# A change to a kernel

A Trainium2 kernel in raw Bass. Each change is traced through the code before it is run; then its result is given, and at the end why.

## The inputs

From the reference program:

~~~python
D_MODEL = 1024
BATCH = 1
SEQ = 512
DEPTH = 1
N_MIXERS = 2
D_RNN = 1280
LRU_BLOCKS = 16
LRU_BLOCK_W = D_RNN // LRU_BLOCKS
CONV_W = 4
LRU_C = 8.0
N_HEADS = 16
N_KV_HEADS = 4
HEAD_DIM = 64
GROUP = N_HEADS // N_KV_HEADS
WINDOW = 128
ATT_BLOCK = WINDOW
Q_DIM = N_HEADS * HEAD_DIM
KV_DIM = N_KV_HEADS * HEAD_DIM
QKV_DIM = Q_DIM + 2 * KV_DIM
N_GROUPS = 4
EXPERTS_PER_GROUP = 8
N_EXPERTS = N_GROUPS * EXPERTS_PER_GROUP
TOP_K = 2
D_EXPERT = 512
MOE_BLOCK = 128
ALPHA = (2 * DEPTH) ** 0.25
BETA = (8 * DEPTH) ** -0.25
LN_EPS = 1e-5
N_REC_LAYERS = (DEPTH + N_MIXERS - 1) // N_MIXERS
N_ATT_LAYERS = DEPTH // N_MIXERS
DEPTH_2 = 2
FOURIER_WIDTH = 512
FOURIER_GROUP = FOURIER_WIDTH // N_GROUPS
CONV_WIDTH = 512
CONV_K = 3
POOL_WIDTH = 512
POOL_GROUP = POOL_WIDTH // N_GROUPS
POOL_WINDOWS = (2, 4, 8, 16)
OUT_GROUP = D_MODEL // N_GROUPS
N_BRANCHES = 3
D_FF = 2816
EPS = 1e-6
OFF_F = 0
OFF_B = OFF_F + FOURIER_WIDTH
OFF_C = OFF_B + CONV_WIDTH
def setup_inputs(seed=0):
    out = dict(first_inputs(seed))
    for name, value in second_inputs(seed + 1).items():
        if name != "x":
            out[name + "_2"] = value
    return out
def setup_inputs(seed=0):
    import zlib
    import numpy as np
    out = dict(_drawn_inputs(seed))
    spreads = {}
    factors = {'rec_b_r': 25.311,
     'rec_b_i': 22.874,
     'moe_b_group': 5.355,
     'moe_b_expert': 4.321,
     'g_ffn1_2': 4.136,
     'pool_scale_2': 22.042,
     'g_ffn2_2': 34.131,
     'g_final_2': 22.911,
     'g_mix_2': 3.591}
    for name, (base, spread) in spreads.items():
        noise = np.random.default_rng([zlib.crc32(name.encode()), seed]).standard_normal(out[name].shape)
        drawn = base * np.exp(spread * noise) if base else spread * noise
        out[name] = __import__('jax').numpy.asarray(drawn.astype(out[name].dtype))
    for name, factor in factors.items():
        out[name] = (out[name] * factor).astype(out[name].dtype)
    return out
~~~

## The kernel

This version passes the check below. Parts that the changes do not touch are left out, as marked.

~~~python
from contextlib import ExitStack
import concourse.bass as bass
from concourse import mybir
F32 = mybir.dt.float32
F32R = mybir.dt.float32r
BF16 = mybir.dt.bfloat16
U32 = mybir.dt.uint32
ALU = mybir.AluOpType
ACT = mybir.ActivationFunctionType
AX_X = mybir.AxisListType.X
P = 128
T = 512
D = 1024
TT = T // P
# ... lines 15 to 20 left out
NG = 4
EPG = 8
NE = NG * EPG
# ... lines 24 to 32 left out
FIRST = P // 2
NPAIR = NE // 2
EXTRA = 2 * T // (FIRST + 1)
FULL = -(-(T - FIRST) // P)
NBLK = NPAIR + EXTRA
# ... lines 38 to 55 left out
C_IOTA = C_UPPER + P
C_GRANK = C_IOTA + P
C_ERANK = C_GRANK + TT * NG
C_EPAIR = C_ERANK + TT * NE
C_EROW = C_EPAIR + TT * NE
C_SLOT = C_EROW + TT * NE
C_REST = C_SLOT + 2 * TT
C_ROW4 = C_REST + 2 * TT
C_EDGE = C_ROW4 + 1
NCONST = C_EDGE + 32
N_COS = T // 2 + 2
DFT_CHUNKS = [(0, [(0, T, 0), (1, N_COS, 0)]),
# ... lines 68 to 73 left out
HALVES = 2
# ... lines 75 to 87 left out
def weight_table(io):
# ... lines 89 to 103 left out
        for pair, name in ((n, "moe1"), (n, "moe3"), (n - 1, "moe2")):
# ... lines 105 to 108 left out
    for l in range(LAYERS):
        for i, name in ((2 * l, "a"), (2 * l + 1, "b")):
# ... lines 111 to 124 left out
            if name == "a":
                def column(c):
                    put(("win", l, c), (0, io["w_in"][l, c], W))
                def dft(n):
                    col, kts = DFT_CHUNKS[n]
# ... lines 130 to 153 left out
    owner, total, slot, landed, before = {}, [0] * NRAW + [16] * 4 + [0] * (NMORE + NOVER + NTOP + NLATE - 4), [], [], []
# ... lines 155 to 180 left out
def bank_table():
    uses, turn = [], [0]
    def use(key, name, count, b=None):
        if b is None:
            b = turn[0] % RING
            turn[0] += 1
        uses.append((key, b, name, count))
# ... lines 188 to 195 left out
    for tt in range(TT):
        for half in range(2):
            use(("turn", tt, half), *(("x1t", 8 * tt + 4 * half + 4) if (tt, half) != (TT - 1, 1) else ("x1v", 1)))
    use("lgt", "lgc", 2)
    for tt in range(TT):
        for half in range(2):
# ... lines 202 to 206 left out
    for n in range(NPAIR + 1):
# ... lines 208 to 212 left out
        if n < NPAIR:
            use(("up", n, 1), "hd", n + 1, 1)
            if n + 1 < NPAIR:
                use(("xt", n + 1, 0), "xea", n + 2, 3)
                use(("xt", n + 1, 1), "xev", n + 2, 4)
        if n >= 1:
# ... lines 219 to 225 stand in the diff
        use(("cb", NPAIR - 1, i), *(("cba", 2 * TT * (NPAIR - 1) + i + 1) if i < TT else ("cbc", i - TT + 1)),
            (0, 1, 4, 2, 3, 7, 5, 6)[i])
    for n in range(DT):
        use(("fin", n), "fta", n + 1, (0, 1, 4, 5, 2, 3, 6, 2)[n])
# ... lines 230 to 276 left out
    place, last = {}, {}
    for key, b, name, count in uses:
        place[key] = (b, last.get(b))
# ... lines 280 to 286 left out
def build(nc, io):
    with ExitStack() as ctx:
# ... lines 289 to 295 left out
        bank = [ctx.enter_context(nc.psum_tensor(f"bank{i}", [P, 512], F32)) for i in range(8)]
# ... lines 297 to 302 left out
        consts = sb("consts", [P, NCONST])
        ones = sb("ones", [P, P])
        sb("pad_ones", [P, 104])
        with ExitStack() as first:
            x_tok = sb("x_tok", [P, TT, D], into=first)
# ... lines 308 to 322 left out
            with ExitStack() as moe:
# ... lines 324 to 333 left out
                place = sb("place", [P, 8, 2 * TT], into=moe)
                oneh = sb("oneh", [P, 2 * TT, P], BF16, moe)
                blkh = sb("blkh", [P, 2 * TT, NBLK], into=moe)
                numb = sb("numb", [P, 2, 2 * TT, NBLK], BF16, moe)
                tabs = sb("tabs", [P, 4, NBLK], into=moe)
                gidx = sb("gidx", [P, NBLK], U32, moe)
# ... lines 340 to 347 left out
                with ExitStack():
                    with ExitStack() as router:
                        x1T = sb("x1T", [P, DT, T], into=router)
                        rt = sb("rt", [P, 16, TT, NE], into=router)
                    with ExitStack() as branch_only:
                        xe = sb("xe", [P, 2, D], into=branch_only)
                        xeT = sb("xeT", [P, 2, D], into=branch_only)
# ... lines 355 to 360 left out
                        numg = sb("numg", [P, 2 * TT, 3, NBLK], BF16, branch_only)
# ... lines 362 to 386 left out
        with ExitStack() as mix:
# ... lines 388 to 390 left out
            pc_lo = sb("pc_lo", [P, 6, T], F32R, mix)
            pf_hi = sb("pf_hi", [P, 4, T], F32R, mix)
            pf_lo = sb("pf_lo", [P, 4, T], F32R, mix)
            tmp = sb("tmp", [P, 4, T], into=mix)
# ... lines 395 to 400 stand in the diff
            if n < PAIR_C:
                return g_hi[:, n - PAIR_A, :], g_lo[:, n - PAIR_A, :]
            if n < PAIR_C + 6:
                return pc_hi[:, n - PAIR_C, :], pc_lo[:, n - PAIR_C, :]
# ... lines 405 to 407 left out
        x1_dram = nc.dram_tensor("x1_rows", (T, D), F32, kind="Internal").ap()
# ... lines 409 to 412 left out
        iota = consts[:, C_IOTA:C_IOTA + P]
        def par(name, k=0):
            c = PCOL[name] + k
            return params[:, c:c + 1]
        loads, load_at, blocks, at = weight_table(io)
        slot, landed, before = slot_table(loads)
# ... lines 419 to 424 left out
        def bank_of(key):
            return bank[bank_place[key][0]]
# ... lines 427 to 463 left out
        def expert_done(name, e, v):
            return s["mu"], load_at[name, e, v] - N_REC + 1
# ... lines 466 to 529 left out
        def tensor_program(e):
# ... lines 531 to 534 left out
            def free_bank(key):
                b, last = bank_place[key]
                if last is not None:
                    e.wait_ge(s[last[0]], last[1])
                return bank[b]
# ... lines 540 to 547 left out
            def spin(n, b=7):
                for _ in range(n):
                    e.matmul(bank[b][:, 0:P], ones[:, :], ones[:, :], start=True, stop=True)
# ... lines 551 to 593 left out
            def turn(tt):
                e.wait_ge(s["xn"], tt + 1)
                for half in range(2):
                    b = free_bank(("turn", tt, half))
                    transpose4(lambda n: x_tok[:, tt, (4 * half + n) * P:(4 * half + n + 1) * P], b).then_inc(s["turn"], 1)
# ... lines 599 to 601 left out
            e.wait_ge(s["par"], 32)
# ... lines 603 to 621 left out
            e.wait_ge(s["lgc"], 1)
# ... lines 623 to 627 left out
            for tt in range(TT):
                for half in range(2):
                    b = free_bank(("back", tt, half))
                    transpose4(lambda n: x1T[:, 4 * half + n, tt * P:(tt + 1) * P], b).then_inc(s["turn"], 1)
            b = free_bank("rank")
            e.wait_ge(s["idx"], 1)
            for tt in range(TT + 1):
                o = b[:, tt * NE:(tt + 1) * NE]
                terms = [(ones_b[:, :], a) for a in range(min(tt, TT))] + ([(upper_b[:, :], tt)] if tt < TT else [])
# ... lines 637 to 648 stand in the diff
                    b = free_bank(("xt", n, half))
                    if half == 0:
                        e.wait_ge(s_gather[n % 2], 16 * (n // 2 + 1))
                    transpose4(lambda q: xe[:, n % 2, (4 * half + q) * P:(4 * half + q + 1) * P], b).then_inc(s["xtn"], 1)
# ... lines 653 to 656 left out
            def up(n):
                for m, name in enumerate(("moe1", "moe3")):
                    b = free_bank(("up", n, m))
                    for v in range(HALVES):
                        w = [unit(name, 2 * n + h, v) for h in range(2)]
                        if m == 0 and v == 0:
                            e.wait_ge(s["xea"], n + 1)
                            e.wait_ge(s["xev"], n + 1)
# ... lines 665 to 689 left out
            def down(n):
                bs = [free_bank(("dn", n, half)) for half in range(2)]
                e.wait_ge(s["htc"], n + 1)
                for v in range(HALVES):
                    w = [unit("moe2", 2 * n + h, v) for h in range(2)]
                    for kk in range(2):
                        q = 2 * v + kk
                        for half, b in enumerate(bs):
                            for h in range(2):
                                o = h * FIRST
                                f = e.matmul(b[o:o + FIRST, :], hT[:, n % 2, q * P + o:q * P + o + FIRST],
                                             w[h][:, kk * W + half * T:kk * W + half * T + T], start=q == 0, stop=q == FET - 1)
                                if kk == 1 and half == 1:
                                    f.then_inc(s["mu"], 1)
# ... lines 704 to 711 stand in the diff
                f.then_inc(s["tbm"], 1)
            spin(16)
            x_turn(0)
            for n in range(NPAIR + 1):
                if n == 2:
                    e.wait_ge(s["cntok"], 1)
                    more = e.value_load(cnt[0:1, 0:1], min_val=0, max_val=EXTRA)
# ... lines 719 to 729 left out
            with e.If(more != 0):
                e.wait_ge(s["cba"], 2 * TT * NPAIR - TT)
                e.wait_ge(s["cbc"], TT)
                for x in range(EXTRA):
                    e.wait_ge(s["b_rows"], 16 * (x + 1))
                    if x >= 1:
                        e.wait_ge(s["b_act"], 6 * x)
# ... lines 737 to 740 left out
                    e.wait_ge(s["b_act"], 6 * x + 2)
# ... lines 742 to 750 left out
                    transpose4(lambda q: hd[:, 0, q * P:(q + 1) * P], bank[4]).then_inc(s["b_pe"], 1)
                    e.wait_ge(s["b_act"], 6 * x + 4)
# ... lines 753 to 758 left out
                    for i in range(2 * TT):
                        tt, half = combined(0)[i]
                        e.wait_ge(s["b_dve"], 12 * x + half + 3)
                        if half:
                            e.wait_ge(s["b_act"], 6 * x + 6)
# ... lines 764 to 767 left out
                e.wait_ge(s["b_dve"], 12 * EXTRA + 6 * TT)
# ... lines 769 to 939 left out
            def mixers(l):
# ... lines 941 to 957 left out
                def time_spectra():
                    bs = [free_bank(("tm", l, g)) for g in range(4)]
                    for n, (_, kts) in enumerate(DFT_CHUNKS):
                        hi, lo = weights(("dft_s", l, n))
                        for g in range(4):
                            col = 0
# ... lines 964 to 1072 left out
        def scalar_program(e):
            made = [0]
            def high(c):
                while made[0] <= min(c, NCH - 1):
# ... lines 1077 to 1089 left out
                    e.activation(split_of(k)[0], source_of(k), ACT.Copy).then_inc(s["hi"], 1)
# ... lines 1091 to 1095 left out
            e.dma_start(params[:, :], io["params"]).then_inc(s["par"], 16)
            e.dma_start(consts[:, :], io["consts"]).then_inc(s["par"], 16)
            for k in range(DT):
                if k % 2 == 0:
                    e.wait_ge(s_xt[k // 2], 16)
                e.activation(x_hi[:, k, :], hs[:, k, :], ACT.Copy).then_inc(s["xhi"], 1)
            c8, minus_c8 = lamw[:, 7, :], lamw[:, 0, :]
            def recur(j):
# ... lines 1104 to 1107 left out
                e.activation(rg[:, r, :], bank_of(("r", j))[:, :], ACT.Sigmoid, bias=par("b_r", j)).then_inc(s["sg"], 1)
# ... lines 1109 to 1111 left out
                e.activation(ig[:, r, :], bank_of(("i", j))[:, :], ACT.Sigmoid, bias=par("b_i", j)).then_inc(s["sg"], 1)
# ... lines 1113 to 1117 left out
                e.activation(th[:, r, :], rg[:, r, :], ACT.Tanh, scale=c8[:, j:j + 1]).then_inc(s["th"], 1)
                e.activation(av[:, r, :], rg[:, r, :], ACT.Exp, scale=minus_c8[:, j:j + 1]).then_inc(s["av"], 1)
# ... lines 1120 to 1122 left out
            def split_y(j):
# ... lines 1124 to 1126 left out
                e.activation(x_hi[:, (DT + j) % RT, :], hs[:, j, :], ACT.Copy).then_inc(s["yhi"], 1)
            for j in range(RT):
# ... lines 1129 to 1134 left out
                e.activation(xrp[:, j % 2, CONV_W - 1:], bank_of(("in", j))[:, :], ACT.Copy).then_inc(s["xr"], 1)
                if j == 0:
                    e.dma_start(bd[:, :, :], io["bd"]).then_inc(s["bd"], 16)
                    e.dma_start(x_tok[:, :, :], io["x"]).then_inc(s["xin"], 16)
                    e.wait_ge(s["par"], 32)
                    e.activation(lamw[:, 0, :], params[:, PCOL["lam"]:PCOL["lam"] + RT], ACT.Abs).then_inc(s["spa"], 1)
                    e.wait_ge(s["spa"], 1)
                    e.activation(lamw[:, 1, :], lamw[:, 0, :], ACT.Exp, scale=-1.0).then_inc(s["spa"], 1)
# ... lines 1143 to 1167 left out
            def turned(tt, half):
                e.wait_ge(s["turn"], 2 * tt + half + 1)
                b = bank_of(("turn", tt, half))
                for n in range(4):
                    k = 4 * half + n
                    e.activation(x1T[:, k, tt * P:(tt + 1) * P], b[:, n * P:(n + 1) * P], ACT.Identity,
                                 scale=par("ln_g", k), bias=par("ln_b", k)).then_inc(s["x1t"], 1)
# ... lines 1175 to 1181 left out
            turned(1, 1)
            turned(2, 0)
            turned(2, 1)
            turned(3, 0)
# ... lines 1186 to 1195 stand in the diff
            e.activation(sm[:, 8, :], sm[:, 7, :], ACT.Exp).then_inc(s["gex"], 1)
            def x_turn(n):
# ... lines 1198 to 1204 stand in the diff
                    e.wait_ge(s["hd"], n - 1)
                e.activation(sil[:, n % 2, :], bank_of(("up", n, 0))[:, :], ACT.Silu).then_inc(s["sil"], 1)
                if n + 1 < NPAIR:
                    x_turn(n + 1)
            def h_turn(n):
                e.wait_ge(s["htn"], n + 1)
                if n >= 2:
                    e.wait_ge(*expert_done("moe2", 2 * n - 3, HALVES - 1))
# ... lines 1213 to 1219 stand in the diff
                    if half:
                        e.wait_ge(*expert_done("moe2", 2 * n + 1, HALVES - 1))
                    e.activation(ye_hi[:, 0, half * T:(half + 1) * T], bank_of(("dn", n, half))[:, :], ACT.Copy,
                                 scale=gtab[:, n:n + 1]).then_inc(s["yea"], 1)
            x_turn(0)
            for n in range(NPAIR + 1):
                if n < NPAIR:
# ... lines 1227 to 1235 left out
            e.wait_ge(s["xtn"], 2 * NPAIR)
            for q in range(TT):
                e.wait_ge(s["cbm"], 2 * TT * (NPAIR - 1) + TT + q + 1)
# ... lines 1239 to 1252 left out
            normed(1)
            normed(2)
            deviation_of(3)
            with e.If(more != 0):
# ... lines 1257 to 1263 stand in the diff
                    e.activation(hT[:, 0, :], bank[4][:, :], ACT.Copy).then_inc(s["b_act"], 1)
                    e.wait_ge(s["b_pe"], 23 * x + 15)
                    for half in range(2):
                        e.activation(ye_hi[:, 0, half * T:(half + 1) * T], bank[5 + half][:, :], ACT.Copy,
                                     scale=gtab[:, NPAIR + x:NPAIR + x + 1]).then_inc(s["b_act"], 1)
                for tt in range(TT):
                    e.wait_ge(s["b_dve"], 12 * EXTRA + 4 * tt + 4)
                    e.activation(st[:, tt, 15:16], st[:, tt, 14:15], ACT.Sqrt).then_inc(s["b_act"], 1)
                e.wait_ge(s["b_dve"], 12 * EXTRA + 6 * TT)
# ... lines 1273 to 1282 left out
            def finish(p, n, name, count):
                j = TILES[n]
                e.wait_ge(s[name], count)
# ... lines 1286 to 1288 left out
                if not FORMS[p]:
                    e.activation(xg_hi[:, j, :], xT[:, j, :], ACT.Copy, scale=par(*GAINS[p][j])).then_inc(s["xgh"], 1)
# ... lines 1291 to 1294 left out
                if n % 2 == 0:
                    e.wait_ge(s["xgf"], f + 1)
                    e.activation(xf_hi[:, k, 0:HALF], t[:, 0, 0:HALF], ACT.Copy, scale=-1.0).then_inc(s["xgh"], 1)
# ... lines 1298 to 1300 left out
                e.activation(xf_hi[:, k, HALF:3 * HALF], t[:, 1, :], ACT.Copy).then_inc(s["xgh"], 1)
                e.wait_ge(s["xgf"], f + 5)
                e.activation(xf_hi[:, k, 3 * HALF:5 * HALF], t[:, 2, :], ACT.Copy).then_inc(s["xgh"], 1)
                e.wait_ge(s["xgf"], f + 6)
                e.activation(xf_hi[:, k, 5 * HALF:7 * HALF], t[:, 3, :], ACT.Copy).then_inc(s["xgh"], 1)
                square(p, n)
            def stream(n):
                if n < DT:
                    j = TILES[n]
                    e.wait_ge(s["fin"], n + 1)
                    e.activation(xT[:, j, :], bank_of(("fin", n))[:, :], ACT.Identity,
                                 scale=par("ln_g", DT + j), bias=par("ln_b", DT + j)).then_inc(s["fta"], 1)
            def first_high(k, form, of, width):
                t = ft[:, k % 2, :, :].rearrange("p a n -> p (a n)")
                e.wait_ge(s["xgf"], 6 * k + (1, 3, 5, 6)[of])
                e.activation(xf_hi[:, k, form * HALF:form * HALF + width], t[:, of * T:of * T + width], ACT.Copy,
                             scale=1.0 if of else -1.0).then_inc(s["xgh"], 1)
# ... lines 1318 to 1333 left out
            def split(g, src):
                e.activation(pair_of(g)[0], src, ACT.Copy).then_inc(s["ghi"], 1)
# ... lines 1336 to 1339 left out
            def up_split(n):
                j = n % UP
                for h in range(2):
                    e.wait_ge(s["mm"], 2 * n + 1 + h)
                    e.activation(g_hi[:, hidden(j) + 2 * h, :], vv[:, n % UP % 2, h, :], ACT.Copy).then_inc(s["ghi"], 1)
            def take(n, key, step, which):
                for m in range(2):
# ... lines 1347 to 1349 left out
                    e.activation(snap[:, m, which, :], bank_of((key, n, m))[:, 0:HALF], ACT.Copy).then_inc(s["snap"], 1)
            def high_e(n):
                for m in range(2):
# ... lines 1353 to 1356 left out
                    e.activation(e_hi[:, m, :], up_raw(i, j, m, 0)[:, T:W], ACT.Copy).then_inc(s["ehi"], 1)
# ... lines 1358 to 1392 left out
            def mixers(l):
# ... lines 1394 to 1420 left out
                for r in range(8):
                    e.wait_ge(*((s["tsm"], 7 * l + r + 1) if r < 7 else released(at["dft_c", l])))
                    e.activation(pair_of(PAIR_A + r)[0], bank_of(("ts", l, r))[:, :], ACT.Copy).then_inc(s["ahi"], 1)
# ... lines 1424 to 1431 left out
                for g in range(4):
# ... lines 1433 to 1438 left out
                    e.activation(tmp[:, q, :], bank_of(("tm", l, g))[:, :], ACT.Copy).then_inc(s["tmc"], 1)
# ... lines 1440 to 1470 left out
        def pool_program(e):
            made = [0]
            def weights(c):
                while made[0] <= min(c + LOOK, N_REC - 1):
                    k = made[0]
                    if on_pool(k):
                        hi, lo = split_of(k)
                        e.wait_ge(s["hi"], k + 1)
                        e.tensor_tensor(lo, raw_of(k), hi.bitcast(F32), ALU.subtract).then_inc(s["lo_pool"], 1)
# ... lines 1480 to 1524 left out
            def gather(n):
                if n == 0:
                    e.wait_ge(s["idx"], 3)
                    e.wait_ge(s["rows"], 1)
                    e.wait_ge(s["x1d"], 16 * TT)
                if n >= 2:
                    e.wait_ge(s["xtn"], 2 * n - 2)
# ... lines 1532 to 1541 stand in the diff
                gather(n)
            e.wait_ge(s["cntok"], 1)
            more = e.value_load(cnt[0:1, 0:1], min_val=0, max_val=EXTRA)
            gather(NPAIR - 1)
            e.wait_ge(s["cba"], 2 * TT * (NPAIR - 1))
            for q in range(TT):
                x = x_tok[:, TT // 2 + q // 2, q % 2 * T:q % 2 * T + T]
                e.wait_ge(s["cbc"], q + 1)
                e.tensor_tensor(x, x, xe[:, q // 2, q % 2 * T:q % 2 * T + T], ALU.add).then_inc(s["cbp"], 1)
            def first_low(key):
                c = at[key]
                hi, lo = split_of(c)
                e.wait_ge(s["hi"], c + 1)
                e.tensor_tensor(lo, source_of(c), hi.bitcast(F32), ALU.subtract).then_inc(s["lo_pool"], 1)
            first_low(("AB", 0, 0, 0))
# ... lines 1557 to 1562 stand in the diff
                for x in range(EXTRA):
                    if x >= 1:
                        e.wait_ge(s["b_pe"], 23 * x - 21)
                    e.indirect_dma_start(
                        xe[:, 0, :], None, x1_dram, bass.IndirectOffsetOnAxis(ap=gidx[:, NPAIR + x:NPAIR + x + 1], axis=0),
                        bounds_check=T - 1, oob_is_err=False).then_inc(s["b_rows"], 16)
                    for n, (name, q) in enumerate([("moe1", q) for q in range(4)] + [("moe3", q) for q in range(4)]
# ... lines 1570 to 1572 left out
                        e.indirect_dma_start(
                            o_raw, None, io[name + "_rows"], bass.IndirectOffsetOnAxis(ap=widx[:, x, q:q + 1], axis=0),
                            bounds_check=NE * P * 4 - 1, oob_is_err=False).then_inc(s["b_weight"], 16)
                e.wait_ge(s["b_dve"], 12 * EXTRA + 6 * TT)
# ... lines 1577 to 1652 left out
        def vector_program(e):
            made = [0]
            def low(c):
                while made[0] <= min(c, NCH - 1):
                    k = made[0]
                    if not on_pool(k):
                        hi, lo = split_of(k)
                        e.wait_ge(s["hi"], k + 1)
                        e.tensor_tensor(lo, source_of(k), hi.bitcast(F32), ALU.subtract).then_inc(s["lo"], 1)
# ... lines 1662 to 1706 left out
            def split_y(j):
                y = (DT + j) % RT
                e.wait_ge(s["yhi"], j + 1)
                e.tensor_tensor(x_lo[:, y, :], hs[:, j, :], x_hi[:, y, :].bitcast(F32), ALU.subtract).then_inc(s["ylo"], 1)
# ... lines 1711 to 1743 left out
            for tt in range(TT + 1):
# ... lines 1745 to 1755 left out
                if tt >= 1:
# ... lines 1757 to 1760 left out
                    e.tensor_scalar(x_tok[:, a, :], x_tok[:, a, :], st[:, a, 12:13], st[:, a, 16:17],
                                    ALU.subtract, ALU.mult).then_inc(s["xn"], 1)
# ... lines 1763 to 1771 left out
            e.tensor_scalar(lgT[:, :], bank[7][0:NG + NE, :], br[:, :], None, ALU.add).then_inc(s["lgc"], 1)
            e.wait_ge(s["lgm"], TT + 1)
            e.tensor_copy(lg[:, :, :], bank_of("lgt")[:, 0:TT * (NG + NE)].rearrange("p (a n) -> p a n", a=TT)) \
                .then_inc(s["lgc"], 1)
            e.wait_ge(s["lgc"], 2)
# ... lines 1777 to 1788 left out
            def step(op):
                steps[0] += 1
                op.then_inc(s["rtc"], 1)
                e.wait_ge(s["rtc"], steps[0])
# ... lines 1793 to 1800 left out
            def largest(vals, value, onehot, scratch):
# ... lines 1802 to 1805 left out
                step(e.tensor_tensor(onehot, scratch, wide(S(4)), ALU.is_equal))
            largest(Rt(6), S(5), Rt(7), Rt(0))
            step(e.scalar_tensor_tensor(
                rt[:, 9, :, :].rearrange("p a n -> p (a n)"), rt[:, 7, :, :].rearrange("p a n -> p (a n)"),
                -4.0 * BIG, rt[:, 6, :, :].rearrange("p a n -> p (a n)"), ALU.mult, ALU.add))
            largest(Rt(9), S(6), Rt(8), Rt(0))
# ... lines 1812 to 1818 stand in the diff
            counts = rt[:, 12, 0, :]
            C = lambda n: rt[:, 12, n, :]
            D_ = lambda n: rt[:, 13, n, :]
            step(e.tensor_scalar(C(1), counts, float(FIRST), None, ALU.is_gt))
            for m in range(1, FULL):
                step(e.scalar_tensor_tensor(C(1), counts, float(FIRST + m * P), C(1), ALU.is_gt, ALU.add))
# ... lines 1825 to 1834 stand in the diff
            step(e.tensor_reduce(RANK, pair, AX_X, ALU.add))
            step(e.tensor_tensor(flat(rt[:, 0:2, :, :]), flat(pick), both(epair), ALU.mult))
            step(e.tensor_reduce(PAIR, pair, AX_X, ALU.add))
            step(e.tensor_tensor(flat(rt[:, 0:2, :, :]), flat(pick), both(erow), ALU.mult))
# ... lines 1839 to 1844 stand in the diff
            step(e.scalar_tensor_tensor(RANK, BLOCK, -float(P), RANK, ALU.mult, ALU.add))
            step(e.tensor_tensor(RANK, RANK, ROW, ALU.add))
            step(e.tensor_scalar(ROW, ROW, -1.0, float(FIRST), ALU.mult, ALU.add))
            step(e.scalar_tensor_tensor(ROW, BLOCK, 0.5, ROW, ALU.is_gt, ALU.mult))
            step(e.tensor_tensor(RANK, RANK, ROW, ALU.add))
            step(e.scalar_tensor_tensor(START, START, float(NPAIR - 1), BLOCK, ALU.add, ALU.add))
# ... lines 1851 to 1853 left out
            step(e.tensor_tensor(
                oneh[:, :, :], iota.unsqueeze(1).to_broadcast([P, 2 * TT, P]),
                place[:, 0, :].unsqueeze(2).to_broadcast([P, 2 * TT, P]), ALU.is_equal))
            step(e.tensor_tensor(
# ... lines 1858 to 1875 stand in the diff
            step(e.tensor_scalar(S(9), S(8), 1.0, None, ALU.add))
            step(e.reciprocal(S(10), S(9)))
            step(e.tensor_tensor(S(11), S(10), S(3), ALU.mult))
            e.tensor_tensor(S(12), S(11), S(8), ALU.mult).then_inc(s["gat"], 1)
            e.tensor_copy(cnt[:, :], C(3)[:, NE - 1:NE]).then_inc(s["cntok"], 1)
            earlier = rt[:, 5:9, :, :].rearrange("p k a n -> p (k a) n")[:, 0:EXTRA, :]
            step(e.tensor_tensor(earlier, C(3).unsqueeze(1).to_broadcast([P, EXTRA, NE]),
                                 iota[:, 0:EXTRA].unsqueeze(2).to_broadcast([P, EXTRA, NE]), ALU.is_le))
            step(e.tensor_reduce(wix[:, :, 0], earlier, AX_X, ALU.add))
# ... lines 1885 to 1895 stand in the diff
                    e.wait_ge(s["rows"], TT + 1)
                elif i == 0:
                    e.wait_ge(s["cba"], 2 * TT * n)
                e.wait_ge(s["cbm"], 2 * TT * n + i + 1)
                x = x_tok[:, tt, half * T:(half + 1) * T]
                e.tensor_tensor(x, x, bank_of(("cb", n, i))[:, :], ALU.add).then_inc(s["cba"], 1)
            def slots(n, col):
                e.tensor_scalar(hoh[:, n % 2, :], tokens[:, :], Tb(2)[:, col:col + 1], None, ALU.is_equal).then_inc(s["hoh"], 1)
            def up(n):
# ... lines 1905 to 1909 left out
                e.wait_ge(*expert_done("moe3", 2 * n + 1, HALVES - 1))
# ... lines 1911 to 1916 left out
            def gate_parts():
                gates = sm[:, 11:13, :].rearrange("p k a -> p (k a)")
# ... lines 1919 to 1922 left out
                step(e.tensor_tensor(grest[:, 1, :], grest[:, 0, :], gpart[:, 1, :], ALU.subtract))
                step(e.tensor_copy(gpart[:, 2, :], grest[:, 1, :]))
                for tt in range(TT):
                    step(e.tensor_scalar(tokens[:, tt * P:(tt + 1) * P], iota, float(tt * P), None, ALU.add))
                for q in range(3):
                    f = e.tensor_tensor(numg[:, :, q, :], blkh[:, :, :],
# ... lines 1929 to 1947 stand in the diff
            for n in range(NPAIR + 1):
                if n < NPAIR:
                    up(n)
                else:
# ... lines 1952 to 1957 left out
            def inverse(a):
# ... lines 1959 to 1964 left out
                else:
                    e.tensor_scalar(x_n[:, a, :], x_tok[:, a, :], st[:, a, 12:13], st[:, a, 16:17],
                                    ALU.subtract, ALU.mult).then_inc(s["xnv"], 1)
# ... lines 1968 to 1981 left out
            with e.If(more != 0):
                e.wait_ge(s["xn2"], TT - 1)
                e.wait_ge(s["xnv"], 1)
                for x in range(EXTRA):
                    e.wait_ge(s["b_pe"], 23 * x + 10)
                    e.wait_ge(s["b_act"], 6 * x + 3)
                    e.tensor_tensor(hd[:, 0, :], sil[:, 0, :], bank[3][:, :], ALU.mult).then_inc(s["b_dve"], 1)
                    e.tensor_scalar(hoh[:, 0, :], tokens[:, :], Tb(2)[:, NPAIR + x:NPAIR + x + 1], None, ALU.is_equal) \
                        .then_inc(s["b_dve"], 1)
                    for half in range(2):
                        o = slice(half * T, (half + 1) * T)
                        e.wait_ge(s["b_act"], 6 * x + half + 5)
                        e.scalar_tensor_tensor(ye_lo[:, 0, o], bank[5 + half][:, :], gtab[:, NPAIR + x:NPAIR + x + 1],
                                               ye_hi[:, 0, o].bitcast(F32), ALU.mult, ALU.subtract).then_inc(s["b_dve"], 1)
# ... lines 1996 to 2003 left out
                e.wait_ge(s["b_dve"], 12 * EXTRA)
                for tt in range(TT):
                    for h in range(2):
                        e.bn_stats(st[:, tt, h * 6:h * 6 + 6], x_tok[:, tt, h * T:(h + 1) * T]).then_inc(s["b_dve"], 1)
                    e.wait_ge(s["b_dve"], 12 * EXTRA + 4 * tt + 2)
                    e.bn_aggr(st[:, tt, 12:14], st[:, tt, 0:12]).then_inc(s["b_dve"], 1)
                    e.wait_ge(s["b_dve"], 12 * EXTRA + 4 * tt + 3)
                    e.tensor_scalar(st[:, tt, 14:15], st[:, tt, 13:14], LN_EPS, None, ALU.add).then_inc(s["b_dve"], 1)
                for tt in range(TT):
                    e.wait_ge(s["b_act"], 6 * EXTRA + tt + 1)
                    e.reciprocal(st[:, tt, 16:17], st[:, tt, 15:16]).then_inc(s["b_dve"], 1)
                    e.wait_ge(s["b_dve"], 12 * EXTRA + 4 * TT + 2 * tt + 1)
                    e.tensor_scalar(x_n[:, tt, :], x_tok[:, tt, :], st[:, tt, 12:13], st[:, tt, 16:17],
                                    ALU.subtract, ALU.mult).then_inc(s["b_dve"], 1)
            low(at["AB", 0, 0, 1])
            def finish(p, n, name, count):
                j = TILES[n]
                e.wait_ge(s[name], count)
# ... lines 2022 to 2025 left out
                if not FORMS[p]:
# ... lines 2027 to 2029 left out
                    e.tensor_scalar(t, xT[:, j, :], par(*GAINS[p][j]), None, ALU.mult).then_inc(s["xgf"], 1)
                    e.wait_ge(s["xgf"], XGF0[p] + n + 1)
                    e.wait_ge(s["xgh"], XGL0[p] + n + 1)
                    e.tensor_tensor(xg_lo[:, j, :], t, xg_hi[:, j, :].bitcast(F32), ALU.subtract).then_inc(s["xgl"], 1)
# ... lines 2034 to 2038 left out
                e.tensor_scalar(t[:, n % 2, :], xT[:, j, :], par(*GAINS[p][j]), None, ALU.mult).then_inc(s["xgf"], 1)
                b11, b12, b21, b22 = t[:, 0, 0:HALF], t[:, 0, HALF:T], t[:, 1, 0:HALF], t[:, 1, HALF:T]
                if n % 2 == 0:
                    e.wait_ge(s["xgf"], f + 1)
                    e.tensor_tensor(t[:, 2, 0:HALF], b11, b12, ALU.subtract).then_inc(s["xgf"], 1)
                    e.wait_ge(s["xgh"], h + 1)
                    e.scalar_tensor_tensor(xf_lo[:, k, 0:HALF], b11, -1.0, xf_hi[:, k, 0:HALF].bitcast(F32),
                                           ALU.mult, ALU.subtract).then_inc(s["xgl"], 1)
                    return
                e.wait_ge(s["xgf"], f + 3)
                e.tensor_tensor(t[:, 3, 0:HALF], b12, b22, ALU.subtract).then_inc(s["xgf"], 1)
                e.tensor_tensor(t[:, 2, HALF:T], b22, t[:, 2, 0:HALF], ALU.add).then_inc(s["xgf"], 1)
                e.wait_ge(s["xgf"], f + 5)
                e.tensor_tensor(t[:, 3, HALF:T], b21, t[:, 2, HALF:T], ALU.subtract).then_inc(s["xgf"], 1)
# ... lines 2053 to 2364 left out
def lay_out(inp):
# ... lines 2366 to 2424 left out
    c[:, C_ERANK:C_ERANK + TT * NE] = np.tile(NE - np.arange(NE), TT)
    c[:, C_EPAIR:C_EPAIR + TT * NE] = np.tile(np.arange(NE) // 2, TT)
    c[:, C_EROW:C_EROW + TT * NE] = np.tile(FIRST * (np.arange(NE) % 2), TT)
    for k in range(2):
        for tt in range(TT):
# ... lines 2430 to 2433 left out
    for half in (1, 2, 4, 8):
# ... lines 2435 to 2440 left out
    half = T // 2
# ... lines 2442 to 2469 left out
~~~

## The check

Each version is built for the chip and then run in the instruction-level simulator with its race detector on. The run must end, and the outputs must be finite and agree with the reference within bounds. A version can fail by a data race, a semaphore race, a deadlock, NaN or inf, wrong values, a read of memory that it has not written, or a refusal by the build. The simulator fills memory that was never written with NaN and refuses most reads of bytes that still belong to an earlier tile.

## Change 1, to the kernel above

~~~diff
--- before.py
+++ after.py
@@ -219,7 +219,8 @@
             use(("dn", n - 1, 0), "yev", 2 * n - 1, 5)
             use(("dn", n - 1, 1), "yev", 2 * n, 6)
         if n == 0:
-            use("gates", "lgc", 5, 5)
+            use("table2", "lgc", 5, 6)
+            use("gates", "lgc", 6, 5)
         if n < NPAIR:
             use(("ht", n), "htc", n + 1, 2)
     for i in range(2 * TT):
@@ -395,6 +396,9 @@
             zc = sb("zc", [P, 2, T + 16], into=mix)
             pp_hi = sb("pp_hi", [P, 2, T], F32R, mix)
             pp_lo = sb("pp_lo", [P, 2, T], F32R, mix)
+        def first_numbers(q):
+            both = numg[:, :, :, :].rearrange("p a q n -> p (a q n)")[:, q * 2 * TT * NE:(q + 1) * 2 * TT * NE]
+            return both.rearrange("p (a m h) -> p a m h", a=2 * TT, h=2)
         def pair_of(n):
             if n < PAIR_A:
                 return pf_hi[:, n, :], pf_lo[:, n, :]
@@ -637,12 +641,14 @@
                 for n, (m, a) in enumerate(terms):
                     f = e.matmul(o, m, chosen[:, a, :], start=n == 0, stop=n == len(terms) - 1)
             f.then_inc(s["rkm"], 1)
-            spin(24)
+            spin(6)
             b = free_bank("table")
             e.wait_ge(s["idx"], 2)
-            for n in range(2 * TT):
-                e.matmul(b[:, 0:NBLK], oneh[:, n, :], numb[:, 0, n, :], start=n == 0, stop=False)
-                f = e.matmul(b[:, 0:NBLK], oneh[:, n, :], numb[:, 1, n, :], start=False, stop=n == 2 * TT - 1)
+            for h in range(2):
+                for n in range(2 * TT):
+                    for q in range(2):
+                        f = e.matmul(b[h * FIRST:(h + 1) * FIRST, 0:NPAIR], oneh[:, n, 0:FIRST], first_numbers(q)[:, n, :, h],
+                                     start=n == 0 and q == 0, stop=n == 2 * TT - 1 and q == 1)
             f.then_inc(s["tbm"], 1)
             def x_turn(n):
                 for half in range(2):
@@ -704,8 +710,14 @@
                                 elif q == FET - 1 and h == 1:
                                     f.then_inc(s["dnm"], 1)
             def gate_table():
+                b = free_bank("table2")
+                e.wait_ge(s["idx"], 4)
+                for n in range(2 * TT):
+                    e.matmul(b[:, 0:EXTRA], oneh[:, n, :], numb[:, 0, n, NPAIR:], start=n == 0, stop=False)
+                    f = e.matmul(b[:, 0:EXTRA], oneh[:, n, :], numb[:, 1, n, NPAIR:], start=False, stop=n == 2 * TT - 1)
+                f.then_inc(s["tbm"], 1)
                 b = free_bank("gates")
-                e.wait_ge(s["idx"], 4)
+                e.wait_ge(s["idx"], 5)
                 for n in range(2 * TT):
                     f = e.matmul(b[:, 0:3 * NBLK], oneh[:, n, :], numg[:, n, :, :].rearrange("p q n -> p (q n)"),
                                  start=n == 0, stop=n == 2 * TT - 1)
@@ -1186,10 +1198,9 @@
             for tt in range(TT):
                 for half in range(2):
                     e.wait_ge(s["turn"], 2 * TT + 2 * tt + half + 1)
+                    e.wait_ge(s["x1d"], 16 * (tt + 1))
                     e.activation(x_tok[:, tt, half * T:(half + 1) * T], bank_of(("back", tt, half))[:, :], ACT.Copy) \
                         .then_inc(s["x1g"], 1)
-                e.wait_ge(s["x1g"], 2 * tt + 2)
-                e.dma_start(x1_dram[tt * P:(tt + 1) * P, :], x_tok[:, tt, :]).then_inc(s["x1d"], 16)
             e.wait_ge(s["gat"], 1)
             e.activation(rt[:, 4, :, 0:NG], rt[:, 3, :, 0:NG], ACT.Exp).then_inc(s["gex"], 1)
             e.wait_ge(s["gat"], 2)
@@ -1198,7 +1209,10 @@
                 e.wait_ge(s["xtn"], 2 * n + 1)
                 if n >= 2:
                     e.wait_ge(*expert_done("moe3", 2 * n - 3, HALVES - 1))
-                e.activation(xeT[:, n % 2, 0:T], bank_of(("xt", n, 0))[:, :], ACT.Copy).then_inc(s["xea"], 1)
+                for k in range(4):
+                    f = e.activation(xeT[:, n % 2, k * P:(k + 1) * P], bank_of(("xt", n, 0))[:, k * P:(k + 1) * P], ACT.Identity,
+                                     scale=par("ln_g", k), bias=par("ln_b", k))
+                f.then_inc(s["xea"], 1)
             def up(n):
                 e.wait_ge(*expert_done("moe1", 2 * n + 1, HALVES - 1))
                 if n >= 2:
@@ -1213,7 +1227,7 @@
                 e.activation(hT[:, n % 2, :], bank_of(("ht", n))[:, :], ACT.Copy).then_inc(s["htc"], 1)
             def down(n):
                 e.wait_ge(s["dnm"], n + 1)
-                e.wait_ge(s["lgc"], 5)
+                e.wait_ge(s["lgc"], 6)
                 if n >= 1:
                     e.wait_ge(s["cbm"], 2 * TT * n)
                 for half in range(2):
@@ -1257,7 +1271,11 @@
                 for x in range(EXTRA):
                     for half in range(2):
                         e.wait_ge(s["b_pe"], 23 * x + half + 1)
-                        e.activation(xeT[:, 0, half * T:(half + 1) * T], bank[half][:, :], ACT.Copy).then_inc(s["b_act"], 1)
+                        for q in range(4):
+                            k = 4 * half + q
+                            f = e.activation(xeT[:, 0, k * P:(k + 1) * P], bank[half][:, q * P:(q + 1) * P], ACT.Identity,
+                                             scale=par("ln_g", k), bias=par("ln_b", k))
+                        f.then_inc(s["b_act"], 1)
                     e.wait_ge(s["b_pe"], 23 * x + 6)
                     e.activation(sil[:, 0, :], bank[2][:, :], ACT.Silu).then_inc(s["b_act"], 1)
                     e.wait_ge(s["b_pe"], 23 * x + 11)
@@ -1532,10 +1550,14 @@
                 e.indirect_dma_start(
                     xe[:, n % 2, :], None, x1_dram, bass.IndirectOffsetOnAxis(ap=gidx[:, n:n + 1], axis=0),
                     bounds_check=T - 1, oob_is_err=False).then_inc(s_gather[n % 2], 16)
+            for tt in range(TT):
+                e.wait_ge(s["xn"], tt + 1)
+                e.dma_start(x1_dram[tt * P:(tt + 1) * P, :], x_tok[:, tt, :]).then_inc(s["x1d"], 16)
             e.wait_ge(s["turn"], 4 * TT)
             e.memset(xe[:, :, :], 0.0).then_inc(s["rows"], 1)
             gather(0)
             gather(1)
+            e.wait_ge(s["x1g"], 2 * TT)
             for tt in range(TT):
                 e.tensor_scalar(x_tok[:, tt, :], x_tok[:, tt, :], ALPHA, 1.0, ALU.mult, ALU.mult).then_inc(s["rows"], 1)
             for n in range(2, NPAIR - 1):
@@ -1557,6 +1579,7 @@
             first_low(("AB", 0, 0, 1))
             with e.If(more != 0):
                 e.wait_ge(s["mu"], UNITS)
+                e.wait_ge(s["idx"], 6)
                 e.wait_ge(s["cbp"], TT)
                 e.memset(o_raw, 0.0).then_inc(s["rows"], 1)
                 e.wait_ge(s["rows"], TT + 2)
@@ -1812,7 +1835,18 @@
             e.tensor_tensor(chosen[:, :, :], Rt(7), Rt(8), ALU.add).then_inc(s["idx"], 1)
             e.tensor_tensor(G(3), gl, gwide(S(0)), ALU.subtract).then_inc(s["gat"], 1)
             e.tensor_tensor(S(7), S(6), S(5), ALU.subtract).then_inc(s["gat"], 1)
+            pick = rt[:, 7:9, :, :]
+            pair = rt[:, 0:2, :, :].rearrange("p k a n -> p (k a) n")
+            flat = lambda ap: ap.rearrange("p k a n -> p k (a n)")
+            for q, col in enumerate((C_SLOT, C_REST)):
+                e.tensor_tensor(first_numbers(q).rearrange("p a m h -> p a (m h)"), pick.rearrange("p k a n -> p (k a) n"),
+                                consts[:, col:col + 2 * TT].unsqueeze(2).to_broadcast([P, 2 * TT, NE]), ALU.mult)
             e.wait_ge(s["rkm"], 1)
+            step(e.tensor_tensor(flat(rt[:, 0:2, :, :]), flat(pick),
+                                 bank_of("rank")[:, 0:TT * NE].unsqueeze(1).to_broadcast([P, 2, TT * NE]), ALU.mult))
+            step(e.tensor_reduce(place[:, 5, :], pair, AX_X, ALU.add))
+            e.tensor_tensor(oneh[:, :, 0:FIRST], iota[:, 0:FIRST].unsqueeze(1).to_broadcast([P, 2 * TT, FIRST]),
+                            place[:, 5, :].unsqueeze(2).to_broadcast([P, 2 * TT, FIRST]), ALU.is_equal).then_inc(s["idx"], 1)
             e.tensor_copy(rt[:, 11:13, :, :].rearrange("p k a n -> p (k a n)")[:, 0:(TT + 1) * NE],
                           bank_of("rank")[:, 0:(TT + 1) * NE]).then_inc(s["lgc"], 1)
             e.wait_ge(s["lgc"], 3)
@@ -1825,10 +1859,16 @@
             step(e.memset(D_(0), 1.0))
             step(e.tensor_tensor_scan(C(3), D_(0), C(1), 0.0, ALU.mult, ALU.add))
             step(e.tensor_tensor(D_(1), C(3), C(1), ALU.subtract))
-            pair = rt[:, 0:2, :, :].rearrange("p k a n -> p (k a) n")
-            pick = rt[:, 7:9, :, :]
+            Tb = lambda n: tabs[:, n, :]
+            def slot_indices(name, lo, hi, count, taken):
+                e.wait_ge(s["tbm"], count)
+                e.tensor_scalar(Tb(0)[:, lo:hi], bank_of(name)[:, 0:hi - lo], 1.0, None, ALU.subtract).then_inc(s["lgc"], 1)
+                e.wait_ge(s["lgc"], taken)
+                step(e.tensor_scalar(Tb(1)[:, lo:hi], Tb(0)[:, lo:hi], 0.0, float(8 * T), ALU.is_lt, ALU.mult))
+                step(e.tensor_tensor(Tb(2)[:, lo:hi], Tb(0)[:, lo:hi], Tb(1)[:, lo:hi], ALU.add))
+                e.tensor_copy(gidx[:, lo:hi], Tb(2)[:, lo:hi]).then_inc(s["idx"], 1)
+            slot_indices("table", 0, NPAIR, 1, 4)
             RANK, PAIR, START, BLOCK, ROW = (place[:, n, :] for n in range(5))
-            flat = lambda ap: ap.rearrange("p k a n -> p k (a n)")
             both = lambda ap: ap.rearrange("p a n -> p (a n)").unsqueeze(1).to_broadcast([P, 2, TT * NE])
             every = lambda ap: ap.unsqueeze(1).to_broadcast([P, 2 * TT, NE])
             step(e.tensor_tensor(flat(rt[:, 0:2, :, :]), flat(pick), both(Rt(11)), ALU.mult))
@@ -1839,6 +1879,15 @@
             step(e.tensor_reduce(ROW, pair, AX_X, ALU.add))
             step(e.tensor_tensor(pair, pick.rearrange("p k a n -> p (k a) n"), every(D_(1)), ALU.mult))
             step(e.tensor_reduce(START, pair, AX_X, ALU.add))
+            def x_turn(n):
+                e.wait_ge(s["xtn"], 2 * n + 2)
+                if n >= 2:
+                    e.wait_ge(*expert_done("moe3", 2 * n - 3, HALVES - 1))
+                for q in range(4):
+                    f = e.tensor_scalar(xeT[:, n % 2, T + q * P:T + (q + 1) * P], bank_of(("xt", n, 1))[:, q * P:(q + 1) * P],
+                                        par("ln_g", 4 + q), par("ln_b", 4 + q), ALU.mult, ALU.add)
+                f.then_inc(s["xev"], 1)
+            x_turn(0)
             step(e.tensor_scalar(BLOCK, RANK, float(FIRST) - 0.5, None, ALU.is_gt))
             for m in range(1, FULL):
                 step(e.scalar_tensor_tensor(BLOCK, RANK, float(FIRST + m * P) - 0.5, BLOCK, ALU.is_gt, ALU.add))
@@ -1858,18 +1907,11 @@
                 blkh[:, :, :], iota[:, 0:NBLK].unsqueeze(1).to_broadcast([P, 2 * TT, NBLK]),
                 place[:, 1, :].unsqueeze(2).to_broadcast([P, 2 * TT, NBLK]), ALU.is_equal))
             e.tensor_tensor(
-                numb[:, 0, :, :], blkh[:, :, :],
-                consts[:, C_SLOT:C_SLOT + 2 * TT].unsqueeze(2).to_broadcast([P, 2 * TT, NBLK]), ALU.mult)
+                numb[:, 0, :, NPAIR:], blkh[:, :, NPAIR:],
+                consts[:, C_SLOT:C_SLOT + 2 * TT].unsqueeze(2).to_broadcast([P, 2 * TT, EXTRA]), ALU.mult)
             e.tensor_tensor(
-                numb[:, 1, :, :], blkh[:, :, :],
-                consts[:, C_REST:C_REST + 2 * TT].unsqueeze(2).to_broadcast([P, 2 * TT, NBLK]), ALU.mult).then_inc(s["idx"], 1)
-            Tb = lambda n: tabs[:, n, :]
-            e.wait_ge(s["tbm"], 1)
-            e.tensor_scalar(Tb(0), bank_of("table")[:, 0:NBLK], 1.0, None, ALU.subtract).then_inc(s["lgc"], 1)
-            e.wait_ge(s["lgc"], 4)
-            step(e.tensor_scalar(Tb(1), Tb(0), 0.0, float(8 * T), ALU.is_lt, ALU.mult))
-            step(e.tensor_tensor(Tb(2), Tb(0), Tb(1), ALU.add))
-            e.tensor_copy(gidx[:, :], Tb(2)).then_inc(s["idx"], 1)
+                numb[:, 1, :, NPAIR:], blkh[:, :, NPAIR:],
+                consts[:, C_REST:C_REST + 2 * TT].unsqueeze(2).to_broadcast([P, 2 * TT, EXTRA]), ALU.mult).then_inc(s["idx"], 1)
             e.wait_ge(s["gex"], 2)
             step(e.tensor_reduce(S(2), G(4), AX_X, ALU.add))
             step(e.reciprocal(S(3), S(2)))
@@ -1885,11 +1927,6 @@
             step(e.tensor_scalar(wix[:, :, 0], wix[:, :, 0], float(4 * P), consts[:, C_ROW4:C_ROW4 + 1], ALU.mult, ALU.add))
             step(e.tensor_tensor(widx[:, :, :], wix[:, :, :].to_broadcast([P, EXTRA, 4]),
                                  iota[:, 0:4].unsqueeze(1).to_broadcast([P, EXTRA, 4]), ALU.add))
-            def x_turn(n):
-                e.wait_ge(s["xtn"], 2 * n + 2)
-                if n >= 2:
-                    e.wait_ge(*expert_done("moe3", 2 * n - 3, HALVES - 1))
-                e.tensor_copy(xeT[:, n % 2, T:D], bank_of(("xt", n, 1))[:, :]).then_inc(s["xev"], 1)
             def combine(n, i):
                 tt, half = combined(n)[i]
                 if n == 0 and i == 0:
@@ -1929,19 +1966,19 @@
                                         gpart[:, q, :].unsqueeze(2).to_broadcast([P, 2 * TT, NBLK]), ALU.mult)
                 f.then_inc(s["idx"], 1)
             def gate_table():
+                slot_indices("table2", NPAIR, NBLK, 2, 5)
                 b = bank_of("gates")
-                e.wait_ge(s["tbm"], 2)
+                e.wait_ge(s["tbm"], 3)
                 step(e.tensor_copy(gtab[:, :], b[:, 2 * NBLK:3 * NBLK]))
                 step(e.tensor_tensor(gtab[:, :], gtab[:, :], b[:, NBLK:2 * NBLK], ALU.add))
                 e.tensor_tensor(gtab[:, :], gtab[:, :], b[:, 0:NBLK], ALU.add).then_inc(s["lgc"], 1)
-                e.wait_ge(s["lgc"], 5)
+                e.wait_ge(s["lgc"], 6)
             def down(n):
                 for half in range(2):
                     o = slice(half * T, (half + 1) * T)
                     e.wait_ge(s["yea"], 2 * n + half + 1)
                     e.scalar_tensor_tensor(ye_lo[:, 0, o], bank_of(("dn", n, half))[:, :], gtab[:, n:n + 1],
                                            ye_hi[:, 0, o].bitcast(F32), ALU.mult, ALU.subtract).then_inc(s["yev"], 1)
-            x_turn(0)
             gate_parts()
             e.wait_ge(s["cntok"], 1)
             more = e.value_load(cnt[0:1, 0:1], min_val=0, max_val=EXTRA)
~~~

### Trace

1. Hunks in order.
 - Bank table: new "table2" in bank 6, released at lgc 5; "gates" moves to lgc 6.
 - `first_numbers(q)`: a view over `numg`.
 - PE "table": two 64-partition groups fed by `oneh[:, n, 0:FIRST]` and `first_numbers`; `spin` goes from 24 to 6.
 - PE `gate_table`: a table2 group, with "gates" now on idx 5.
 - ACT: the `x1_dram` store leaves, and a wait `x1d >= 16*(tt+1)` enters.
 - ACT `x_turn`, `down` and the If block: ln scale and bias on xeT, lgc 6.
 - Pool: four `x1_dram` stores after `xn`, a wait on x1g 8, idx 6 in the If.
 - DVE: early numbers, place[5], oneh, `slot_indices`, an earlier `x_turn(0)`, numb only from NPAIR up, tbm 3.

2. Sizes. EXTRA = 1024 // 65 = 15, NPAIR = 16, NBLK = 31. `numg` holds 8*3*31 = 744 bf16 per partition. `first_numbers(1)` ends at 2*8*32 = 512, so it fits, and a=8, m=16, h=2 gives 256. The table operand `[:, n, :, h]` is 16 columns at step 2, matching `b[h*64:(h+1)*64, 0:NPAIR]`.

3. Do the two table groups clear each other? h=0 writes partitions 0-63 (quadrants 0, 1) and h=1 writes 64-127 (quadrants 2, 3). The Trainium skill's PSUM page makes the cleared region bank by written quadrants, so they are independent. Each has one start (n=0, q=0) and one stop (n=7, q=1).

4. idx on DVE: chosen 1, small oneh 2, gidx first part 3, numb tail 4, gate_parts 5, gidx tail 6. Waits: rank 1, table 2, gather(0) 3, table2 4, gates 5, Pool If 6. All match. tbm runs 1 table, 2 table2, 3 gates; the DVE waits are 1, 2, 3. lgc runs 1, 2, 3 rank, 4 table, 5 table2, 6 gates; ACT `down` waits 6. These agree.

5. Buffers written twice. The full `oneh` and later `numg` writes follow `e.wait_ge(s["tbm"], count)` with count 1, so PE has finished reading the early versions. `numb[..., :NPAIR]` is no longer written, but table2 reads only `NPAIR:`. `numg` belongs to `branch_only`, declared after `router` ends, so it may share bytes with router tensors; lines 355 to 360 that would place it are left out, and nothing can be settled there.

6. Is the slot meaning kept? Rank times pick, summed, is the slot number within an expert; only ranks 0..63 match `iota[:, 0:FIRST]`. Expert 2m+h lands in column m, rows h*64 upward, which is the old ROW offset for the first block. The rank product takes one PSUM input and one SBUF input, legal for DVE, and precedes the lgc 3 release of the bank.

7. Values of xe. Pool stores `x_tok` after `xn`, so rows are normalised without gain and bias. Both xeT halves now apply ln_g and ln_b, k = 0..3 on ACT and 4..7 on DVE, and the If block applies 0..7. Empty rows become ln_b rather than zero, but an empty slot has index -1 + 4096 and matches no token in `tokens`, and its gate column is 0. The values hold.

8. Does the earlier DVE `x_turn(0)` hang? It needs xtn 2, from PE after gather(0). That needs idx 3 (already posted by DVE), rows 1, turn 16 and x1d 64. PE's last group of back transposes needs a bank freed by ACT's x1g, and ACT waits on x1d, which Pool feeds from xn alone. No cycle appears.

9. The new store and its readers. Pool runs:
 `e.wait_ge(s["xn"], tt + 1)`
 `e.dma_start(x1_dram[...], x_tok[:, tt, :]).then_inc(s["x1d"], 16)`
 for tt = 0..3, with no wait on x1d between issues. Once xn reaches 4, all four can be in flight.

10. ACT then overwrites those bytes. For each tt and half it runs `e.wait_ge(s["x1d"], 16 * (tt + 1))` and then the activation into `x_tok[:, tt, half*T:...]`. At tt=0 the wait is 16, at tt=1 it is 32, at tt=2 it is 48, at tt=3 it is 64. Can increments other than those of stores 0..tt satisfy it?

11. The Trainium skill's DMA page says a DMA posts its 16 as separate engine completions, that completion is not ordered between DMAs, and that with two in flight on one semaphore a wait for a prefix total can pass before the earlier one has landed. Its advice is one semaphore per in-flight slot. Example: store 0 has posted 12 and store 1 has posted 4. x1d reads 16, and ACT overwrites x_tok[:, 0] while four engines may still be reading it.

12. Does another wait close it? ACT also waits turn 8 + 2*tt + half + 1. That orders PE's transposes and the xn writes, but no DMA completion. Pool's gather waits x1d 64, and that comes after the ACT overwrite or beside it. At tt=3 the wait of 64 needs all four stores, so it is sound; tt=0, 1 and 2 are not. The removed ACT version stored after its own activation, and the only printed x1d wait was the total of 64, which all four must meet. Elsewhere the kernel gives in-flight DMAs apart semaphores (`s_gather[n % 2]`, `s_xt[k // 2]`).

13. The x1g wait on Pool (8) precedes the ALPHA scaling, so x_tok is complete there. Pool's DMA source is written by DVE and the wait on xn covers it. Those close.

14. Weighing. Index counts, banks and values close. The partial x1d waits do not: 16, 32 and 48 can be met by different stores' increments, with nothing ordering them. A data race on x_tok would follow from it, but the ambiguous wait comes first. The one doubt is whether the detector treats stores from one queue as completing in order. A semaphore race is the forecast.

Verdict before the run: it fails with a semaphore race (chance of passing: 23 in 100).

### Result

The version failed with a semaphore race.

~~~text
SemaphoreRace: Activation (I-1726) waits for semaphore $204 s_x1d >= 16, which can be met by Pool (I-12405) (incremented it to 16) and also by Pool (I-12411) (incremented it to 64): on hardware the wait may pass after either.
~~~

## Trying a fix

Steps 9 to 12 found this fault: Activation's I-1726 is the tt=0 wait for s_x1d >= 16, and Pool's I-12405 and I-12411 are increments from different stores. The same line yields 32 and 48. Waiting for all four stores' 64 cures all three and needs no new semaphore.

~~~diff
--- before.py
+++ after.py
@@ -1199,5 +1199,5 @@
                 for half in range(2):
                     e.wait_ge(s["turn"], 2 * TT + 2 * tt + half + 1)
-                    e.wait_ge(s["x1d"], 16 * (tt + 1))
+                    e.wait_ge(s["x1d"], 16 * TT)
                     e.activation(x_tok[:, tt, half * T:(half + 1) * T], bank_of(("back", tt, half))[:, :], ACT.Copy) \
                         .then_inc(s["x1g"], 1)
~~~

The total of 64 can be met only when all four Pool stores have finished, so no store can still be reading x_tok when ACT writes it. The stores wait only for xn up to 4, which PE's earlier turns already needed, so no cycle arises. The open risk is a second fault hidden by the first, above all the early writes into numg, whose place beside the router's tensors is not printed. Chance of passing: 80 in 100.

The patched version passed the check.

The run confirms the one-line patch in the simulator; the patched version was not run on a chip. It cures the fault and keeps Pool's early stores. It gives up an overlap: the copies into `x_tok` for tt = 0, 1 and 2 now also wait for later stores. The same line served all the prefix waits, so no other printed place needs mending. The forecast's risk about `numg` did not show in this run.

## Why change 1 failed

A wait for at least a count is sound when each increment that it does not count is ordered after the wait, or after the increments that it counts. At tt = 0 the increments of stores 1 to 3 are ordered after neither. The Trainium skill's DMA page gives the reason on the chip: engines finish independently, so eight engines done with stores 0 and 1 make up one store's total while eight still owe store 0.

Before the change, Pool's ALPHA scaling was the next writer of `x_tok`, and `gather(0)` had already waited for the full total.

A chip could be harmed (not run). ACT may overwrite `x_tok[:, 0, ...]` with the gained, biased rows while store 0 still reads that tile, and for rows stored that way `x_turn` would then apply `ln_g` and `ln_b` again.

The trace in hindsight. Steps 9 to 12 decided it and hold. Recounted, EXTRA 15, NBLK 31, 744 elements, idx 1 to 6, tbm 1 to 3 and lgc to 6 agree with the code.

Step 7 is false in "Empty rows become ln_b rather than zero": the memset of `xe` runs once, before `gather(0)`, so from n = 2 an empty row keeps whatever its buffer held, which may be a row gathered for an earlier pair; the sentence holds only for n = 0 and 1. The index 4095 still matches no token.

Step 5 rested on left-out lines about `numg`; the patched version shows that the simulator accepts that placement. Step 14's doubt, whether the detector orders same-queue stores, is settled by the message: it does not for this wait.

To carry over. Where several DMAs raise one semaphore, list for each wait the increments that it does not count. Each of them must be ordered after the wait, or after the increments that the wait counts. Where one is ordered after neither, wait for the total of all of them, add the missing order, or give the DMAs separate semaphores.
